# A change to a kernel

A Trainium2 kernel in raw Bass. Each change is traced through the code before it is run; then its result is given, and at the end why.

## The inputs

From the reference program:

~~~python
D_MODEL = 1024
BATCH = 1
SEQ = 1024
DEPTH = 1
CTX_LEN = 256
GRID_W = 64
HEAD_DIM = 128
N_HEADS_GDN = 4
N_HEADS_RET = 4
W_GDN = N_HEADS_GDN * HEAD_DIM
W_RET = N_HEADS_RET * HEAD_DIM
MIX_WIDTH = W_GDN + W_RET
IN_COLS = 4 * W_GDN + 4 * N_HEADS_GDN + 4 * W_RET
CONV_K = 5
CHUNK = 64
D_FF = ((8 * D_MODEL + 3 * 256 - 1) // (3 * 256)) * 256
ROPE_THETA = 10000.0
ROPE_SEQ_PAIRS = 16
ROPE_ROW_PAIRS = 24
ROPE_COL_PAIRS = 24
HALF = HEAD_DIM // 2
NORM_EPS = 1e-6
HEAD_DIM_2 = 64
ROPE_BASE = 10000.0
EPS = 1e-6
BLK = 128
A_HEADS = 8
A_KV_HEADS = 2
WINDOW = 128
SSM_HEADS = 16
SSM_HEADDIM = 64
SSM_INNER = SSM_HEADS * SSM_HEADDIM
SSM_GROUPS = 2
SSM_STATE = 128
SSM_CONV = 3
SSM_CHUNK = 128
SSM_BC = SSM_GROUPS * SSM_STATE
SSM_XBC = SSM_INNER + 2 * SSM_BC
C_HEADS = 8
C_KV_HEADS = 2
D_FF_2 = 2816
FFN_CONV = 3
A_Q_W = A_HEADS * HEAD_DIM_2
A_KV_W = A_KV_HEADS * HEAD_DIM_2
C_Q_W = C_HEADS * HEAD_DIM_2
C_KV_W = C_KV_HEADS * HEAD_DIM_2
def setup_inputs(seed=0):
    out = dict(first_inputs(seed))
    for name, value in second_inputs(seed + 1).items():
        if name != "x":
            out[name + "_2"] = value
    return out
def setup_inputs(seed=0):
    import zlib
    import numpy as np
    out = dict(_drawn_inputs(seed))
    spreads = {}
    factors = {'gdn_norm_g': 3.543,
     'ret_norm_g': 3.171,
     'ctx_2': 5.016,
     'norm1_2': 4.718,
     'norm2_2': 3.719,
     'a_sink_2': 8.0,
     'ssm_conv_b_2': 8.0,
     'ssm_D_2': 8.0,
     'ssm_norm_2': 7.468,
     'c_q_norm_2': 8.0,
     'c_k_norm_2': 8.0,
     'ffn_conv_b_2': 8.0}
    for name, (base, spread) in spreads.items():
        noise = np.random.default_rng([zlib.crc32(name.encode()), seed]).standard_normal(out[name].shape)
        drawn = base * np.exp(spread * noise) if base else spread * noise
        out[name] = jnp.asarray(drawn.astype(out[name].dtype))
    for name, factor in factors.items():
        out[name] = (out[name] * factor).astype(out[name].dtype)
    return out
~~~

## The kernel

This version passes the check below. Parts that the changes do not touch are left out, as marked.

~~~python
import numpy as np
D, CT, NL, TT = 1024, 256, 1024, 1280
NC, CX = 10, 2
DFF = 2816
NF = DFF // 128
LAT = [(0, 512), (512, 512)]
ALL = [(0, 256), (256, 512), (768, 512)]
EPS = 1e-6
QS = 128 ** -0.5
def const_tables():
    p = np.arange(128)
    i, j = p[:, None], p[None, :]
# ... lines 13 to 32 left out
    off, at = {}, 0
# ... lines 34 to 73 left out
    off, at = {}, 0
# ... lines 75 to 81 left out
def build(nc, io, out):
# ... lines 83 to 85 left out
    AF, OP = mybir.ActivationFunctionType, mybir.AluOpType
# ... lines 87 to 106 left out
        def after(self, *key):
            return self.sem, self.at.get(key, 0) if counting[0] else self.at[key]
        def now(self):
            return self.sem, self.n
# ... lines 111 to 128 left out
        def after(self, *key):
            return self.s.after(self.name, *key)
        def now(self):
            return self.s.now()
# ... lines 133 to 141 left out
        def then_inc(self, sem, by):
            return self
# ... lines 144 to 146 left out
        def wait_ge(self, sem, v):
            if counting[0] or v <= 0:
                return
            if self.met.get(sem.name, 0) < v:
                self.met[sem.name] = v
                self.q.wait_ge(sem, v)
        def matmul(self, o, l, r, start=True, stop=True):
            return Counted() if counting[0] else self.q.matmul(o, l, r, start=start, stop=stop)
# ... lines 155 to 158 left out
        def activation(self, o, i, f, **k):
            return Counted() if counting[0] else self.q.activation(o, i, f, **k)
        def ln_exp_table(self):
            if not counting[0]:
                self.q.preload_act_table_set("natural_log_exp_and_others")
# ... lines 164 to 166 left out
        def tensor_tensor(self, o, a, b, op):
            return Counted() if counting[0] else self.q.tensor_tensor(o, a, b, op)
        def tensor_scalar(self, o, a, s1, s2, *ops):
            return Counted() if counting[0] else self.q.tensor_scalar(o, a, s1, s2, *ops)
        def stt(self, o, a, s, b, op0, op1):
            return Counted() if counting[0] else self.q.scalar_tensor_tensor(o, a, s, b, op0, op1)
# ... lines 173 to 184 left out
        def dma_start(self, o, i):
            return Counted() if counting[0] else self.q.dma_start(o, i)
# ... lines 187 to 191 left out
        def take(self, *key):
            i = len(self.order)
            assert self.place.setdefault(key, i) == i, key
            self.order.append(key)
            return self.bufs[i % len(self.bufs)]
        def freed(self, *key):
            i = self.place[key] - len(self.bufs)
            if i < 0:
                return self.left_by(self.prior, self[key])
            return self.free.get(self.order[i], []) if counting[0] else self.free[self.order[i]]
# ... lines 202 to 212 left out
        def give(self, key, *evs):
            self.free[key] = list(evs)
# ... lines 215 to 228 left out
        for st in stages:
# ... lines 230 to 235 left out
    NSLOT = 2
    slots = Ring([sb(f"wslot{i}", [8 * 256]) for i in range(NSLOT)])
    slot_in = [Sem(f"w{i}", 16) for i in range(NSLOT)]
    sqr = Ring([sb(f"sq{i}", [512]) for i in range(3)])
    bank = [ctx.enter_context(nc.psum_tensor(f"bank{i}", [128, 512], f32)) for i in range(8)]
# ... lines 241 to 245 left out
    def P(n, a=0, b=None):
        o, e = poff[n]
        return par[:, o + a:(e if b is None else o + b)]
    ident, ones = C("ident"), C("ones")
    def eps(times):
        i = (1, 64, 128).index(times)
        return C("eps", i, i + 1)
    hs = [slice(x * 128, (x + 1) * 128) for x in range(4)]
# ... lines 254 to 260 left out
        for ev in slots.freed(*key):
            e.wait_ge(*ev)
        for j, (w, k0, nk, c0, wd, at) in enumerate(parts):
            src = w[k0 * 128:(k0 + nk) * 128, c0:c0 + wd].rearrange("(t p) m -> p t m", p=128)
            e.dma_start(v[:, 0:nk, at:at + wd], src).then_inc(slot_in[i](*key, j, j == len(parts) - 1), 16)
    def loaded(*key, parts=1):
        return slot_in[slots.place.get(key, 0) % NSLOT].after(*key, parts - 1, True)
# ... lines 268 to 284 left out
        def act(self, e):
            e.activation(self.scv[:, :, 0], P(self.cname), AF.Silu).then_inc(self.st.act("sc0"), 1)
            e.activation(self.scv[:, :, 1], P(self.xname), AF.Silu).then_inc(self.st.act("sc"), 1)
# ... lines 288 to 312 left out
                e.tensor_copy(self.rows[g % 2], banks[self.nm, g][0:2, 0:256]).then_inc(st.dve("row", g), 1)
# ... lines 314 to 335 left out
        def pool(self, e, n):
            for t in n:
                if t == 0:
                    self.fetch(e, 0)
                    self.fetch(e, 1)
                if t + 2 < len(self.todo):
                    self.fetch(e, t + 2)
                v = self.aw[t][:, :].rearrange("p (k m) -> p k m", m=128)
                e.wait_ge(*self.aw_in[t % 3].after(t))
                ada, _, w = self.todo[t]
                e.tensor_tensor(v, v, ada.scv[:, :, w].unsqueeze(2).to_broadcast([128, 8, 128]), OP.mult).then_inc(self.st.pool("p", t), 1)
# ... lines 347 to 360 left out
        def pe(self, e, t):
            t -= 1
            if 0 <= t < len(self.todo):
                b = self.bk.take("ada", t)
                for ev in self.bk.freed("ada", t):
                    e.wait_ge(*ev)
                e.wait_ge(*self.st.dve.after("r", t))
                e.matmul(b[:, 0:1], self.acc[t][:, :], ones[:, 0:1]).then_inc(self.st.pe("c", t), 1)
                self.acc.give((t,), self.st.pe.now())
    class Rms:
        def __init__(self, st, nm, x, nk, rngs, inv, rstd, banks, first=0, ring=sqr, adder=None):
# ... lines 372 to 379 left out
        def square(self, e, n0, n, ks=range(8)):
# ... lines 381 to 385 left out
        def root(self, e, n0, n):
            r = self.rstd[:, n0:n0 + n]
            e.wait_ge(*self.st.pe.after(self.nm, "sum", n0, self.nk - 1))
            e.activation(r, self.banks[self.nm, n0][:, 0:n], AF.Ln, scale=self.inv, bias=eps(1)).then_inc(self.st.act(self.nm, "ln", n0), 1)
            self.banks.give((self.nm, n0), self.st.act.now())
            e.wait_ge(*self.st.act.now())
            e.activation(r, r, AF.Exp, scale=-0.5).then_inc(self.st.act(self.nm, "rs", n0), 1)
# ... lines 393 to 400 left out
        def adds(self, e, ks=range(1, 8)):
            for n0, n in self.rngs:
                for k in ks:
                    sq, was = self.ring[self.nm, n0, k][:, 0:n], self.ring[self.nm, n0, k - 1][:, 0:n]
                    e.wait_ge(*self.st.act.after(self.nm, "sq", n0, k))
                    e.wait_ge(*(self.adder.after(self.nm, "sq", n0, k - 1) if k > 1 else self.st.act.after(self.nm, "sq", n0, 0)))
                    e.tensor_tensor(sq, sq, was, OP.add).then_inc(self.adder(self.nm, "sq", n0, k), 1)
# ... lines 408 to 423 left out
        def dve(self, e, i):
            st, gs, (n0, n), w = self.st, self.gs, self.rngs[i], self.which[i]
            e.wait_ge(*st.dve.after(self.nm, "gs", w))
            for k in range(0, 8, 2):
                a = self.h(k, n0, n)
                e.wait_ge(*self.units[n0, k].after(self.nm, "u", n0, k))
                e.tensor_scalar(a, a, gs[:, w * 8 + k:w * 8 + k + 1], self.shift(k, w), OP.mult, OP.add).then_inc(st.dve(self.nm, "h", n0, k), 1)
        def act(self, e, i):
            (n0, n), w = self.rngs[i], self.which[i]
            e.wait_ge(*self.st.dve.after(self.nm, "gs", w))
            for k in range(1, 8, 2):
                a = self.h(k, n0, n)
                e.wait_ge(*self.units[n0, k].after(self.nm, "u", n0, k))
                e.activation(a, a, AF.Identity, scale=self.gs[:, w * 8 + k:w * 8 + k + 1], bias=self.shift(k, w)).then_inc(self.st.act(self.nm, "h", n0, k), 1)
# ... lines 438 to 462 left out
        def act(e):
            e.ln_exp_table()
            e.wait_ge(*d.after(nm, "abs"))
            e.activation(ex, ex, AF.Exp, scale=-1.0).then_inc(a(nm, "exp"), 1)
            e.wait_ge(*d.after(nm, "u"))
            e.activation(q, u, AF.Ln).then_inc(a(nm, "ln"), 1)
# ... lines 469 to 484 left out
    row = sb("row", [512])
# ... lines 486 to 498 left out
        n0, n = ALL[i]
# ... lines 500 to 566 left out
        for n0, n in ALL:
# ... lines 568 to 633 left out
        for ev in bk_p.freed("kk", c):
# ... lines 635 to 710 left out
            e.tensor_tensor(R2[:, :, j + 1:16, 0:w], R2[:, :, j + 1:16, 0:w], t, OP.add).then_inc(d("row", B, j), 1)
# ... lines 712 to 795 left out
        at = (6 + CT if m < 4 else 2 if n0 == 0 else 6) + n0
# ... lines 797 to 800 left out
        for n0, n in ALL:
# ... lines 802 to 851 left out
                product(e, b[:, 0:n], [(wtile(s, k, m % 2 * 128), h1(k, n0, n)) for k in range(8)]).then_inc(gp.pe("mm", m, n0), 1)
# ... lines 853 to 882 left out
        for n0, n in ALL:
# ... lines 884 to 1090 left out
        for ev in gp.ends() + [hs_out.after("out"), ks_out.after("out")]:
# ... lines 1092 to 1109 left out
    def gs_pe(e):
# ... lines 1111 to 1145 left out
        def ks(s):
# ... lines 1147 to 1299 left out
                e.tensor_copy(o[:, :], b[:, :]).then_inc(gs.dve("S", s, d), 1)
# ... lines 1301 to 1401 left out
    class Gate:
        def __init__(self, nm, col, h, y, gname, there, ready):
            self.st, self.nm, self.col, self.h, self.y, self.gname, self.there, self.ready = Stage(nm), nm, col, h, y, gname, there, ready
            self.sq = sb("sq" + nm, [4 * NL])
# ... lines 1406 to 1413 left out
        def act(self, e):
# ... lines 1415 to 1420 left out
            def root(x):
                rst = self.rsts.take("r", x)
                for ev in self.rsts.freed("r", x):
                    e.wait_ge(*ev)
                e.ln_exp_table()
                for n0, n in LAT:
                    e.wait_ge(*st.pe.after("norm", x, n0))
                    e.activation(rst[:, n0:n0 + n], self.bk["norm", x, n0][:, 0:n], AF.Ln, scale=1.0 / 128, bias=eps(1)).then_inc(st.act("ln", x, n0), 1)
                    self.bk.give(("norm", x, n0), st.act.now())
                for n0, n in LAT:
                    e.wait_ge(*st.act.after("ln", x, n0))
                    e.activation(rst[:, n0:n0 + n], rst[:, n0:n0 + n], AF.Exp, scale=-0.5).then_inc(st.act("rs", x, n0), 1)
# ... lines 1433 to 1461 left out
                    product(e, b[:, 0:n], [(wtile(s, k, m % 2 * 128), self.h(k, CT + n0, n)) for k in range(8)]).then_inc(st.pe("mm", m, n0), 1)
# ... lines 1463 to 1498 left out
    gg1.bk, gg1.tiles = bk_r, at1
# ... lines 1500 to 1516 left out
        for i, (n0, n) in enumerate([ALL[1], ALL[2], ALL[0]]):
# ... lines 1518 to 1576 left out
            product(e, b[:, 0:n], [(wtile(s, k, m % 2 * 128), hb(k, n0, n)) for k in range(8)]).then_inc(rp.pe("mm", *t), 1)
# ... lines 1578 to 1670 left out
            e.tensor_tensor(rp_dst(*t), rtmp[t[:3]][:, 0:n], tn[:, 0:n], OP.add).then_inc(rp.dve("sum", *t), 1)
# ... lines 1672 to 1695 left out
    rs = Stage("rs", rp)
# ... lines 1697 to 1758 left out
                e.tensor_copy(nxt[:, :], b[:, :]).then_inc(rs.dve("S", c, d), 1)
# ... lines 1760 to 1816 left out
    def rg_pe(e):
        barrier(e, rs)
        for x in range(4):
            for n0, n in LAT:
# ... lines 1821 to 1823 left out
                e.matmul(b[:, 0:n], ones, yl[:, gg2.at(x, n0, n)]).then_inc(rg.pe("mean", x, n0), 1)
        gg2.pe(e)
    def rg_dve(e):
        barrier(e, rs)
        for x in range(4):
            for n0, n in LAT:
                a = gg2.at(x, n0, n)
                e.wait_ge(*rg.pe.after("mean", x, n0))
                e.stt(yr[:, a], bk_g["mean", x, n0][:, 0:n], -1.0 / 128, yl[:, a], OP.mult, OP.add).then_inc(rg.dve("c", x, n0), 1)
# ... lines 1833 to 1839 left out
        for i, (n0, n) in enumerate(ALL[1:]):
# ... lines 1841 to 1844 left out
    class Split:
        def __init__(self, nm, n=2):
            self.ring = Ring([(sb(f"{nm}h{i}", [1024], f32r), sb(f"{nm}l{i}", [1024], f32r)) for i in range(n)])
        def parts(self, key, nk):
            return [t[:, 0:nk * 128].rearrange("p (t m) -> p t m", m=128) for t in self.ring[key]]
        def act(self, e, st, key, wkey, nk, m, nparts, before=()):
            self.ring.take(*key)
            for ev in self.ring.freed(*key):
                e.wait_ge(*ev)
            for ev in before:
                e.wait_ge(*ev)
            src = slots[wkey][:, :].rearrange("p (t m) -> p t m", m=256)[:, 0:nk, m:m + 128]
            e.wait_ge(*loaded(*wkey, parts=nparts))
            e.activation(self.parts(key, nk)[0], src, AF.Copy).then_inc(st.act("cut", *key), 1)
        def dve(self, e, st, key, wkey, nk, m, last):
            src = slots[wkey][:, :].rearrange("p (t m) -> p t m", m=256)[:, 0:nk, m:m + 128]
            hv, lv = self.parts(key, nk)
            e.wait_ge(*st.act.after("cut", *key))
# ... lines 1863 to 1870 stand in the diff
            ws = slice(k * 128, (k + 1) * 128)
            xh, xl = xs(k)
            e.matmul(o, wh[:, ws], xh, start=k == 0, stop=False)
            e.matmul(o, wh[:, ws], xl, start=False, stop=False)
            i = e.matmul(o, wl[:, ws], xh, start=False, stop=k == nk - 1)
        return i
# ... lines 1877 to 1881 left out
    def spread_row(e, rc, n0, n, b):
        for c in range(n // 128):
            i = e.matmul(b[:, hs[c]], rc[:, n0 // 128 + c:n0 // 128 + c + 1].to_broadcast([128, 128]), ident)
        return i
    class SumSq:
        def __init__(self, nm, x, rc, there):
            self.st, self.x, self.rc, self.there = Stage(nm, sums[0].st if sums else None), x, rc, there
            sums.append(self)
        def act(self, e, k, n0, n):
            sq = sqr.take(self, n0, k)
            for ev in sqr.freed(self, n0, k):
                e.wait_ge(*ev)
# ... lines 1894 to 1921 stand in the diff
            return self.st.pe.after("row", n0)
    class SumSq2(SumSq):
        def pe_tile(self, e, k, n0, n):
            if k == 0 and n0 == 0:
                e.wait_ge(*fn.dve.after("g2"))
                e.matmul(bank[6][:, 0:16], ident, C("offF", 112, 128), start=True, stop=False).then_inc(self.st.pe("zero"), 1)
            e.wait_ge(*self.st.act.after("sq", n0, k))
            for c in range(4):
                at = (n0 // 128 + c) * 2
                i = e.matmul(bank[6][:, at:at + 2], sqr[self, n0, k][:, hs[c]], gf2[:, k * 2:k * 2 + 2], start=False, stop=k == 7 and at == 14)
            i.then_inc(self.st.pe("sum", n0, k), 1)
            sqr.give((self, n0, k), self.st.pe.now())
    class OutProj:
        def __init__(self, nm, w, y, x, gate, sp2):
            self.st, self.nm, self.w, self.y, self.x, self.gate = Stage(nm), nm, w, y, x, gate
# ... lines 1937 to 1947 left out
        def act(self, e):
            for k in range(8):
                for n0, n in LAT:
                    e.activation(self.yh[:, k * NL + n0:k * NL + n0 + n], self.y(k, n0, n), AF.Copy).then_inc(self.st.act("y", k, n0), 1)
                if k == 0:
                    self.cut_act(e, 0)
            for j in range(8):
                if j < 7:
                    self.cut_act(e, j + 1)
                for n0, n in LAT:
                    self.sp2.act(e, j, n0, n)
            self.sp2.act_root(e)
        def dve(self, e, x_ready, prep=lambda e, j: None):
            for k in range(8):
                for n0, n in LAT:
                    a = slice(k * NL + n0, k * NL + n0 + n)
                    e.wait_ge(*self.st.act.after("y", k, n0))
                    e.tensor_tensor(self.yl[:, a], self.y(k, n0, n), self.yh[:, a].bitcast(f32), OP.subtract).then_inc(self.st.dve("y", k, n0), 1)
# ... lines 1966 to 1977 left out
        def pe(self, e):
            todo = [(j, n0, n) for j in range(8) for n0, n in LAT]
            for i, (j, n0, n) in enumerate(todo):
                b = self.bk.take("mm", self.nm, j, n0)
                for ev in self.bk.freed("mm", self.nm, j, n0):
                    e.wait_ge(*ev)
                e.wait_ge(*self.st.dve.after("cut", self.nm, j))
                wh, wl = self.split.ring[self.nm, j]
                product3(e, b[:, 0:n], wh, wl, lambda k: self.xs(k, n0, n), 8,
                         lambda k: [self.st.dve.after("y", k, n0)]).then_inc(self.st.pe("mm", j, n0), 1)
                if n0:
                    self.split.ring.give((self.nm, j), self.st.pe.now())
            self.sp2.pe(e)
        def pool(self, e):
            for j in range(8):
                for n0, n in LAT:
                    self.sp2.pool(e, j, n0, n)
    x1 = sb("x1", [8 * NL])
# ... lines 1996 to 2005 left out
    def op1_sp(e):
        op1.sp(e, (0, 1))
        barrier(e, gg2.st)
        e.dma_start(x1[:, :].rearrange("p (k t) -> p k t", t=NL), io["xT"]).then_inc(x1_in("in"), 16)
# ... lines 2010 to 2021 left out
    FP = 4
    class Ffn:
        def __init__(self, nm, split, ups, down, x, gate, mv, gname, ss_in, conv):
# ... lines 2025 to 2039 left out
            self.ada, self.tiles = None, []
            for f0 in range(0, NF, FP):
                nf = min(FP, NF - f0)
                self.tiles += [("u", f, w) for f in range(f0, f0 + nf) for w in range(2)]
                self.tiles += [("d", f0, m) for m in range(8)]
        def wkey(self, t):
            kind, f, m = t
            return (self.nm, kind, f) if kind == "u" else (self.nm, kind, f, m // 2)
        def sp(self, e):
            for t in self.tiles:
                kind, f, m = t
                if kind == "u" and m == 0:
                    load(e, self.wkey(t), [(self.ups[0][0], 0, 8, self.ups[0][1] + f * 128, 128, 0), (self.ups[1][0], 0, 8, self.ups[1][1] + f * 128, 128, 128)])
                elif kind == "d" and m % 2 == 0:
# ... lines 2054 to 2063 stand in the diff
            for n0, n in LAT:
                for k in range(8):
                    e.wait_ge(*self.st.dve.after("t", k, n0))
                    e.activation(self.hi[:, k * NL + n0:k * NL + n0 + n], self.tr[k, n0][:, 0:n], AF.Identity, bias=self.shift(k)).then_inc(self.st.act("h", k, n0), 1)
        def norm_dve(self, e):
            d = self.st.dve
            e.stt(gs1[:, 0:8], self.mv[:, 32:40, 0], 1.0, P(self.gname), OP.add, OP.mult).then_inc(d("gs"), 1)
            def low(k, n0, n):
                a = slice(k * NL + n0, k * NL + n0 + n)
                e.wait_ge(*self.st.act.after("h", k, n0))
                e.stt(self.lo[:, a], self.tr[k, n0][:, 0:n], self.shift(k), self.hi[:, a].bitcast(f32), OP.add, OP.subtract).then_inc(d("l", k, n0), 1)
                self.tr.give((k, n0), d.now())
            for n0, n in LAT:
                e.wait_ge(*d.after("gs"))
                e.wait_ge(*self.ss_in.rs(n0))
                for k in range(8):
# ... lines 2080 to 2082 left out
                    e.stt(tmp[:, 0:n], self.x(k, n0, n), gs1[:, k:k + 1], self.ss_in.row(n0)[:, 0:n], OP.mult, OP.mult).then_inc(d("t", k, n0), 1)
                    if k:
                        low(k - 1, n0, n)
                low(7, n0, n)
# ... lines 2087 to 2092 stand in the diff
                    b = self.bk.take(t, n0)
                    for ev in self.bk.freed(t, n0):
                        e.wait_ge(*ev)
                    e.wait_ge(*st.dve.after("cut", *t))
                    wh, wl = self.split.ring[t]
                    if kind == "u":
                        product3(e, b[:, 0:n], wh, wl, lambda k: self.hs(k, n0, n), nk, lambda k: [st.dve.after("l", k, n0)]).then_inc(st.pe("mm", t, n0), 1)
                    else:
                        product3(e, b[:, 0:n], wh, wl, lambda k: self.as_(k, n0, n), nk, lambda k: [st.pool.after("a", f + k, n0)]).then_inc(st.pe("mm", t, n0), 1)
                self.split.ring.give(t, st.pe.now())
                if self.ada:
                    self.ada.pe(e, self.tiles.index(t))
                if kind == "d" and f + FP >= NF and m >= 2 and not self.conv:
# ... lines 2106 to 2112 stand in the diff
        def act(self, e):
            st = self.st
            pf, pb = (poff["ffn_conv_w_2"][0], poff["ffn_conv_b_2"][0]) if self.conv else (0, 0)
            def keep(f, n0, n, src):
                a = slice(f % FP * NL + n0, f % FP * NL + n0 + n)
                if f >= FP:
                    e.wait_ge(*st.pe.after("mm", ("d", f // FP * FP - FP, 7), 512))
                e.wait_ge(*st.dve.after("up", f, n0))
                e.activation(self.ah[:, a], src, AF.Copy).then_inc(st.act("a", f, n0), 1)
            for i, t in enumerate(self.tiles):
# ... lines 2123 to 2129 stand in the diff
                        continue
                    b = self.bk[t, n0]
                    if m:
                        keep(f, n0, n, self.gacc[f,][:, n0:n0 + n] if self.conv else self.szr[f, n0][:, 0:n])
                    elif self.conv:
# ... lines 2135 to 2143 left out
                        if n0:
# ... lines 2145 to 2148 left out
                            e.activation(acc[:, :], raw[:, 0:NL], AF.Identity, scale=par[:, pf + f:pf + f + 1], bias=par[:, pb + f:pb + f + 1]).then_inc(st.act("tap", f), 1)
                            e.wait_ge(*st.dve.after("tap", f, 2))
                            e.activation(acc[:, :], acc[:, :], AF.Silu).then_inc(st.act("silu", f), 1)
                    else:
                        sz = self.szr.take(f, n0)
                        for ev in self.szr.freed(f, n0):
                            e.wait_ge(*ev)
# ... lines 2156 to 2166 stand in the diff
                kind, f, m = t
                if i + 1 < len(self.tiles):
                    self.cut_dve(e, self.tiles[i + 1])
                if self.ada:
                    self.ada.dve(e, i)
                if kind == "u" and m == 0:
                    if self.conv:
                        raw, acc = self.graw[f,], self.gacc[f,]
                        e.wait_ge(*st.act.after("tap", f))
                        for j in (1, 2):
                            e.stt(acc[:, :], raw[:, j:j + NL], par[:, pf + j * 22 + f:pf + j * 22 + f + 1], acc[:, :], OP.mult, OP.add).then_inc(st.dve("tap", f, j), 1)
# ... lines 2178 to 2184 stand in the diff
                        e.wait_ge(*st.act.after("silu", *((f,) if self.conv else (f, n0))))
                        e.wait_ge(*st.pe.after("mm", t, n0))
                        e.tensor_tensor(a, a, b[:, 0:n], OP.mult).then_inc(st.dve("up", f, n0), 1)
                    else:
                        a = self.x(m, n0, n)
                        e.wait_ge(*st.pe.after("mm", t, n0))
                        if f:
                            e.wait_ge(*st.dve.after("x", f - FP, m, n0))
                        elif self.ada:
# ... lines 2194 to 2199 stand in the diff
                for i in range(2):
                    e.memset(self.graw.bufs[i][:, :], 0.0).then_inc(st.pool("pad", i), 1)
            if self.ada:
                e.wait_ge(*st.dve.after("l", 7, 512))
                self.ada.pool(e, [0])
            for i, (kind, f, m) in enumerate(self.tiles):
                for n0, n in LAT if kind == "u" and m else ():
                    a = slice(f % FP * NL + n0, f % FP * NL + n0 + n)
                    src = self.gacc[f,][:, n0:n0 + n] if self.conv else self.szr[f, n0][:, 0:n]
                    e.wait_ge(*st.act.after("a", f, n0))
                    e.tensor_tensor(self.al[:, a], src, self.ah[:, a].bitcast(f32), OP.subtract).then_inc(st.pool("a", f, n0), 1)
                    if not self.conv:
                        self.szr.give((f, n0), st.pool.now())
                if self.conv and kind == "u" and m:
# ... lines 2214 to 2226 stand in the diff
    ffn1 = Ffn("ffn1", sp_f, [(io["w_ffn_in"], 0), (io["w_ffn_in"], DFF)], io["w_ffn_out"], X1, lambda m: ad1.mv[:, 40 + m, 0:1],
               ad1.mv, "norm_ffn_g", op1.sp2, False)
    ad2 = Ada("ad2", io["w_mod_2"], "b_mod_2", "c_2", "c_ctx_2", mod2, sc2, None, [], None)
# ... lines 2230 to 2233 left out
    def ffn1_act(e):
        barrier(e, op1.st, op1.sp2.st)
        ad2.act(e)
        ffn1.cut_act(e, ffn1.tiles[0])
# ... lines 2238 to 2267 left out
    def fn_g2(e):
        g2 = gf2[:, :].rearrange("p (k w) -> p k w", w=2)
        e.tensor_copy(g2[:, :, 0], ones[:, 0:8]).then_inc(fn.dve("g1"), 1)
        e.tensor_tensor(g2[:, :, 1], P("final_g"), P("final_g"), OP.mult).then_inc(fn.dve("g2"), 1)
# ... lines 2272 to 2274 left out
        S = bank[6][:, 0:16].rearrange("p (c w) -> p c w", w=2)
# ... lines 2276 to 2285 left out
        for n0, n in LAT:
# ... lines 2287 to 2292 left out
    def fn_act(e):
# ... lines 2294 to 2296 left out
        def root(r, s, key):
            e.activation(r, s, AF.Ln, scale=1.0 / D, bias=eps(1)).then_inc(a("ln", key), 1)
            e.wait_ge(*a.now())
            e.activation(r, r, AF.Exp, scale=-0.5).then_inc(a(key), 1)
# ... lines 2301 to 2303 left out
        def squares(ks):
            for k in ks:
                sq = sqr.take("cx", k)
# ... lines 2307 to 2315 left out
        for n0, n in ALL[1:] + ALL[:1]:
# ... lines 2317 to 2340 left out
    xs, BT, Bt, CTm = rb("xs", [NC * 512]), rb("BT", [TT]), rb("Bt", [NC * 128]), rb("CTm", [NL])
    def c32(t):
        return t[:, :].rearrange("p (c x) -> p c x", x=32)
    class SsmProj:
# ... lines 2345 to 2433 left out
                    product(e, b[:, 0:n], [(wtile(s, k, j % 2 * 128), hv2(k, n0, n)) for k in range(8)]).then_inc(st.pe("mm", f, n0), 1)
# ... lines 2435 to 2444 left out
        def act(self, e):
# ... lines 2446 to 2459 left out
            for j, f in enumerate(self.tiles):
# ... lines 2461 to 2484 left out
                bias = par[:, self.cb + f:self.cb + f + 1]
# ... lines 2486 to 2542 left out
        def pool(self, e):
            st = self.st
            barrier(e, *self.before)
            e.wait_ge(*xs_out.after(7))
            for i in range(2):
                e.memset(self.raws.bufs[i][:, :], 0.0).then_inc(st.pool("pad", i), 1)
            f = 8 + self.g
            acc = self.accs["acc", f]
            e.wait_ge(*st.act.after("silu", f))
            e.tensor_copy(BT[:, 0:256], acc[:, 0:256]).then_inc(st.pool("BT", 0), 1)
            e.tensor_copy(BT[:, 256:TT], acc[:, 258:1282]).then_inc(st.pool("BT", 1), 1)
    r64 = "p (x n) -> p x n"
    class SsmScan:
# ... lines 2556 to 2586 left out
        def parts(self, st, c):
# ... lines 2588 to 2638 left out
        def pe(self, e):
# ... lines 2640 to 2666 left out
            def inside(i):
# ... lines 2668 to 2674 left out
                for h in range(8):
                    for m in (i - 1, i):
                        last = e.matmul(b[:, h * 64:(h + 1) * 64], self.Mx[m][:, h * 128:(h + 1) * 128],
# ... lines 2678 to 2799 left out
        def pool(self, e):
# ... lines 2801 to 2829 left out
                    e.tensor_tensor(self.yc(c), self.yc(c), self.ys[s, d][:, :], OP.add).then_inc(st.pool("add", s, d), 1)
                    self.ys.give((s, d), st.pool.now())
            def step(i):
                if i < 18:
                    s, d = self.todo[i]
                    if s:
                        c = order[d][s]
                        col = self.col(c, d)
                        hv = self.H[d][:, :].rearrange(r64, n=64)
# ... lines 2839 to 2895 left out
        for i, (m, n0, n) in enumerate(ZB):
# ... lines 2897 to 2904 left out
        for kind, m in tiles:
# ... lines 2906 to 2917 left out
        kind, m = ZT[t]
        sp_z.act(e, sz, (kind, m), (kind + "0", m // 2), 8, m % 2 * 128, 1)
    def cut_dve(e, t):
        kind, m = ZT[t]
        sp_z.dve(e, sz, (kind, m), (kind + "0", m // 2), 8, m % 2 * 128, m % 2 and t > 1)
    def sz_pe(e):
        barrier(e, sc_[1].st)
        for t, (kind, m) in enumerate(ZT):
            for n0, n in LAT:
# ... lines 2927 to 2935 left out
                wh, wl = sp_z.ring[kind, m]
# ... lines 2937 to 2954 left out
        for n0, n in LAT:
# ... lines 2956 to 2965 left out
        for t, (kind, m) in enumerate(ZT[0:8]):
# ... lines 2967 to 2997 left out
        for i, (m, n0, n) in enumerate(OB):
# ... lines 2999 to 3007 left out
        for n0, n in LAT:
# ... lines 3009 to 3013 left out
        for i, (m, n0, n) in enumerate(ZB):
# ... lines 3015 to 3038 left out
        for i, (m, n0, n) in enumerate(OB):
# ... lines 3040 to 3051 left out
    class Merge:
# ... lines 3053 to 3094 left out
        def pe(self, e):
            st, bk = self.st, self.bk
            barrier(e, *self.before)
            for m, n0, n in self.blocks:
# ... lines 3099 to 3105 left out
                else:
                    e.wait_ge(*st.dve.after("cut", self.nm, m))
                    wh, wl = self.split.ring[self.nm, m]
# ... lines 3109 to 3176 left out
    class AttGroup:
        def __init__(self, at, g, before):
# ... lines 3179 to 3212 left out
            tiles, later = self.tiles(), range(self.early + 1, 8)
# ... lines 3214 to 3226 left out
        def gate(self, b):
            return self.g * 4 + b // 2, b % 2 * 512
        def gate_early_pe(self, e, b):
# ... lines 3230 to 3236 left out
            wh, wl = sp_z.ring[self.nm, "g", m]
# ... lines 3238 to 3284 left out
        def cut_act(self, e, kind, m, of=None):
            self = of or self
            key, wkey, at = self.cut_of(kind, m)
            sp_z.act(e, self.cut_stage(kind, m), key, wkey, 8, at, 2 if kind == "k" else 1)
        def cut_dve(self, e, kind, m, of=None):
            self = of or self
            key, wkey, at = self.cut_of(kind, m)
# ... lines 3292 to 3315 left out
        def lags(self, j):
            ln, lr = (None, j - 1) if self.win else (j - 1, j - 2)
# ... lines 3318 to 3320 left out
        def item_pe(self, e, t):
# ... lines 3322 to 3327 left out
            wh, wl = sp_z.ring[self.nm, kind, m]
# ... lines 3329 to 3335 left out
        def operands(self, e):
            last = self.items[-1]
# ... lines 3338 to 3363 left out
        def proj_act(self, e):
# ... lines 3365 to 3368 left out
            for j in range(len(self.items) + 3):
# ... lines 3370 to 3395 left out
                if tr:
                    kind, m, n0, n = tr
                    src = self.fqs[tr] if self.turns(tr) else self.raws[tr]
# ... lines 3399 to 3407 left out
        def proj_dve(self, e):
            st, bk = self.sj, self.bk
            for j in range(len(self.items) + 3):
# ... lines 3411 to 3414 left out
                if tr:
                    kind, m, n0, n = tr
                    l0 = n0 - CT
                    src = self.raws[tr]
                    if self.turns(tr):
                        src = self.fqs.take(*tr)
# ... lines 3421 to 3475 left out
        def tiles(self):
# ... lines 3477 to 3483 left out
        def pe(self, e):
            st = self.st
            def maxima(n, i):
                xs, ks, kn, _ = self.maxima(n)[i]
# ... lines 3488 to 3500 left out
            def scores(n, j, c):
# ... lines 3502 to 3512 left out
                last = j == len(self.chunks(n)) - 1
                if last and not self.win:
                    self.Q2.give((n,), st.pe.now())
            def av(n, j, c):
                last = j == len(self.chunks(n)) - 1
# ... lines 3518 to 3567 left out
        def dve(self, e):
            st, d = self.st, self.st.dve
            def maxima(n, i):
                xs, ks, kn, at = self.maxima(n)[i]
# ... lines 3572 to 3631 left out
            def put(n):
                b, r = self.bo[n,], self.rr[n,]
                e.wait_ge(*d.after("r", n))
                for x in range(2):
                    o = self.at.y[x * 64:x * 64 + 64, self.g * 2 * NL:(self.g * 2 + 2) * NL].rearrange("p (m n) -> p m n", n=NL)[:, :, n * 128:(n + 1) * 128]
                    v, w = (a[0:64, :].rearrange("p (m x n) -> p m x n", x=2, n=128)[:, :, x, :] for a in (b, r))
                    e.tensor_tensor(o, v, w, OP.mult).then_inc(d("y", n, x), 1)
                self.bo.give((n,), d.now())
                self.rr.give((n,), d.now())
# ... lines 3641 to 3733 left out
    class Attention:
# ... lines 3735 to 3779 left out
        def v_tokens(self, e):
            bk = self.groups[0].bk
            for c0, nn in ((0, 2), (2, 4), (6, 4)):
                e.wait_ge(*self.sv.pe.after("vt", c0))
                for g in range(2):
                    e.wait_ge(*self.st.pool.after("one", g))
                    src = bk["vt", c0][:, 0:nn * 128].rearrange("p (c x) -> p c x", x=128)[:, :, g * 64:g * 64 + 64]
# ... lines 3787 to 3789 left out
        def v_low(self, e):
            bk = self.groups[0].bk
            for c0, nn in ((0, 2), (2, 4), (6, 4)):
                e.wait_ge(*self.sv.act.after("v", c0, 1))
                for g in range(2):
                    src = bk["vt", c0][:, 0:nn * 128].rearrange("p (c x) -> p c x", x=128)[:, :, g * 64:g * 64 + 64]
# ... lines 3796 to 3808 left out
        def pe(self, e):
            if self.win:
                e.wait_ge(*sz.dve.after("hc"))
            e.wait_ge(*self.sv.dve.after("cut", "v", self.br))
            wh, wl = sp_z.ring["v", self.br]
            for n0, n in ALL:
                b = self.bk.take("v", n0)
                for ev in self.bk.freed("v", n0):
                    e.wait_ge(*ev)
                product3(e, b[:, 0:n], wh, wl, h_halves(n0, n), 8).then_inc(self.st.pe("v", n0), 1)
            sp_z.ring.give(("v", self.br), self.st.pe.now())
            for gr in self.groups:
                gr.proj_pe(e)
                gr.operands(e)
                gr.pe(e)
# ... lines 3824 to 3897 left out
    def X2r(k, n0, n):
        return x2[:, k * NL + n0:k * NL + n0 + n]
# ... lines 3900 to 3905 left out
    ffn2 = Ffn("ffn2", sp_f2, [(io["ffn_w_gate_2"], 0), (io["ffn_w_up_2"], 0)], io["ffn_w_down_2"], X2r, lambda m: ad2.mv[:, 40 + m, 0:1],
               ad2.mv, "norm2_2", op2.sp2, True)
    ln = Stage("ln")
    def op2_pool(e):
        barrier(e, mg2.st)
        e.wait_ge(*xs_out.after(7))
        e.dma_start(x2[:, :], io["xspill"]).then_inc(x2_in("in"), 16)
# ... lines 3913 to 3916 left out
    def op2_dve(e):
        barrier(e, mg2.st)
        def norm(e, j):
            for n0, n in LAT:
                a = X2r(j, n0, n)
                e.wait_ge(*ln.pe.after("row", n0))
                e.stt(a, a, P("final_g", j, j + 1), bank[7 - n0 // 512][:, 0:n], OP.mult, OP.mult).then_inc(ln.dve("x1", j, n0), 1)
            e.wait_ge(*ln.dve.now())
        op2.dve(e, lambda: x2_in.after("in"), norm)
    def op2_pe(e):
        barrier(e, mg2.st)
        for n0, n in LAT:
            spread_row(e, rn1, n0, n, bank[7 - n0 // 512]).then_inc(ln.pe("row", n0), 1)
        op2.pe(e)
    def ffn2_act(e):
        barrier(e, op2.st, op2.sp2.st)
        ffn2.cut_act(e, ffn2.tiles[0])
        ffn2.norm_act(e)
        ffn2.act(e)
    def ffn2_dve(e):
# ... lines 3937 to 3955 stand in the diff
                e.wait_ge(*ln.dve.after("x", k, n0))
                e.dma_start(out[:, k, n0:n0 + n], X2r(k, n0, n)).then_inc(out_sem("x", k, n0), 16)
        e.wait_ge(*out_sem.after("x", 7, 512))
# ... lines 3959 to 4008 left out
    def dve(e):
# ... lines 4010 to 4023 left out
        att1.dve(e)
        mg1.dve(e)
        att2.dve(e)
# ... lines 4027 to 4033 stand in the diff
        gs_pool(e)
        gate1_pool(e)
        rp_pool(e)
# ... lines 4037 to 4112 left out
def kernel(**inputs):
# ... lines 4114 to 4118 left out
    io = {n: nc.dram_tensor("in_" + n, v.shape, _mybir.dt.from_np(v.dtype), kind="ExternalInput").ap() for n, v in arrays.items()}
    io["xspill"] = nc.dram_tensor("xspill", (128, 8 * NL), _mybir.dt.float32, kind="Internal").ap()
    for n in ("kspill", "vspill"):
        io[n] = nc.dram_tensor(n, (TT, 512), _mybir.dt.float32, kind="Internal").ap()
    io["kks"] = nc.dram_tensor("kks", (TT, 512), _mybir.dt.float32, kind="Internal").ap()
    io["gcT"] = nc.dram_tensor("gcT", (80, 128), _mybir.dt.float32, kind="Internal").ap()
    io["acsT"] = nc.dram_tensor("acsT", (320, 128), _mybir.dt.float32, kind="Internal").ap()
    io["gspill"] = nc.dram_tensor("gspill", (128, 8 * NL), _mybir.dt.float32, kind="Internal").ap()
    io["hspill"] = nc.dram_tensor("hspill", (128, 8 * TT), _mybir.dt.float32, kind="Internal").ap()
    io["mspill"] = nc.dram_tensor("mspill", (128, 8 * NL), _mybir.dt.float32, kind="Internal").ap()
    io["zspill"] = nc.dram_tensor("zspill", (128, 8 * NL), _mybir.dt.float32, kind="Internal").ap()
# ... lines 4130 to 4134 left out
~~~

## The check

Each version is built for the chip and then run in the instruction-level simulator with its race detector on. The run must end, and the outputs must be finite and agree with the reference within bounds. A version can fail by a data race, a semaphore race, a deadlock, NaN or inf, wrong values, a read of memory that it has not written, or a refusal by the build. The simulator fills memory that was never written with NaN and refuses most reads of bytes that still belong to an earlier tile.

## Change 1, to the kernel above

~~~diff
--- before.py
+++ after.py
@@ -1863,8 +1863,11 @@
             e.tensor_tensor(lv, src, hv.bitcast(f32), OP.subtract).then_inc(st.dve("cut", *key), 1)
             if last:
                 slots.give(wkey, st.dve.now())
-    def product3(e, o, wh, wl, xs, nk, before=None):
+    def product3(e, o, wh, wl, xs, nk, before=None, between=()):
         for k in range(nk):
+            for at, put in between:
+                if at == k:
+                    put()
             if before:
                 for ev in before(k):
                     e.wait_ge(*ev)
@@ -1894,28 +1897,40 @@
             e.wait_ge(*self.there(k, n0))
             e.activation(sq[:, 0:n], self.x(k, n0, n), AF.Square).then_inc(self.st.act("sq", n0, k), 1)
         def pool(self, e, k, n0, n):
-            if k:
+            if 0 < k < 7:
                 sq, was = sqr[self, n0, k][:, 0:n], sqr[self, n0, k - 1][:, 0:n]
                 e.wait_ge(*self.st.act.after("sq", n0, k))
                 e.wait_ge(*(self.st.pool.after("sq", n0, k - 1) if k > 1 else self.st.act.after("sq", n0, 0)))
                 e.tensor_tensor(sq, sq, was, OP.add).then_inc(self.st.pool("sq", n0, k), 1)
                 sqr.give((self, n0, k - 1), self.st.pool.now())
+        def pe_sum(self, e, n0):
+            e.wait_ge(*self.st.pool.after("sq", n0, 6))
+            e.wait_ge(*self.st.act.after("sq", n0, 7))
+            for c in range(4):
+                o = bank[6][:, n0 // 128 + c:n0 // 128 + c + 1]
+                e.matmul(o, sqr[self, n0, 6][:, hs[c]], ones[:, 0:1], start=True, stop=False)
+                i = e.matmul(o, sqr[self, n0, 7][:, hs[c]], ones[:, 0:1], start=False, stop=True)
+            i.then_inc(self.st.pe("sum", n0), 1)
+            for k in (6, 7):
+                sqr.give((self, n0, k), self.st.pe.now())
+        def pe_row(self, e, n0):
+            e.wait_ge(*self.st.act.after("rs", n0))
+            spread_row(e, self.rc, n0, 512, self.row(n0)).then_inc(self.st.pe("row", n0), 1)
         def pe(self, e):
             for n0, n in LAT:
-                e.wait_ge(*self.st.pool.after("sq", n0, 7))
-                for c in range(4):
-                    i = e.matmul(bank[6][:, n0 // 128 + c:n0 // 128 + c + 1], sqr[self, n0, 7][:, hs[c]], ones[:, 0:1])
-                i.then_inc(self.st.pe("sum", n0), 1)
-                sqr.give((self, n0, 7), self.st.pe.now())
-            e.wait_ge(*self.st.act.after("rs"))
+                self.pe_sum(e, n0)
             for n0, n in LAT:
-                spread_row(e, self.rc, n0, n, self.row(n0)).then_inc(self.st.pe("row", n0), 1)
+                self.pe_row(e, n0)
+        def root(self, e, n0):
+            a = self.rc[:, n0 // 128:n0 // 128 + 4]
+            e.wait_ge(*self.st.pe.after("sum", n0))
+            e.activation(a, bank[6][:, n0 // 128:n0 // 128 + 4], AF.Ln, scale=1.0 / D, bias=eps(1)).then_inc(self.st.act("ln", n0), 1)
+            e.wait_ge(*self.st.act.now())
+            e.activation(a, a, AF.Exp, scale=-0.5).then_inc(self.st.act("rs", n0), 1)
         def act_root(self, e):
             e.ln_exp_table()
-            e.wait_ge(*self.st.pe.after("sum", 512))
-            e.activation(self.rc[:, :], bank[6][:, 0:8], AF.Ln, scale=1.0 / D, bias=eps(1)).then_inc(self.st.act("ln"), 1)
-            e.wait_ge(*self.st.act.now())
-            e.activation(self.rc[:, :], self.rc[:, :], AF.Exp, scale=-0.5).then_inc(self.st.act("rs"), 1)
+            for n0, n in LAT:
+                self.root(e, n0)
         def row(self, n0):
             return bank[7 - n0 // 512]
         def rs(self, n0):
@@ -2054,10 +2069,81 @@
                     load(e, self.wkey(t), [(self.down, f, min(FP, NF - f), m * 128, 256, 0)])
         def nk(self, t):
             return 8 if t[0] == "u" else min(FP, NF - t[1])
+        def last(self, t):
+            return self.conv and t[0] == "d" and t[1] + FP >= NF
+        def quad(self, m):
+            nk = NF - self.tiles[-1][1]
+            at = slice(m % 4 * nk * 128, (m % 4 + 1) * nk * 128)
+            return [b[:, at] for b in self.split.ring["quad", m // 4]]
         def cut_act(self, e, t):
-            self.split.act(e, self.st, t, self.wkey(t), self.nk(t), t[2] % 2 * 128, 2 if t[0] == "u" else 1)
+            if not self.last(t):
+                self.split.act(e, self.st, t, self.wkey(t), self.nk(t), t[2] % 2 * 128, 2 if t[0] == "u" else 1)
+            elif t[2] % 4 == 0:
+                self.split.ring.take("quad", t[2] // 4)
+                for ev in self.split.ring.freed("quad", t[2] // 4):
+                    e.wait_ge(*ev)
+                for m in range(t[2], t[2] + 4):
+                    k = ("d", t[1], m)
+                    src = slots[self.wkey(k)][:, :].rearrange("p (t m) -> p t m", m=256)[:, 0:self.nk(k), m % 2 * 128:m % 2 * 128 + 128]
+                    e.wait_ge(*loaded(*self.wkey(k), parts=1))
+                    e.activation(self.quad(m)[0].rearrange("p (t m) -> p t m", m=128), src, AF.Copy).then_inc(self.st.act("cut", *k), 1)
         def cut_dve(self, e, t):
-            self.split.dve(e, self.st, t, self.wkey(t), self.nk(t), t[2] % 2 * 128, t[2] % 2)
+            if not self.last(t):
+                self.split.dve(e, self.st, t, self.wkey(t), self.nk(t), t[2] % 2 * 128, t[2] % 2)
+            elif t[2] % 4 == 0:
+                for m in range(t[2], t[2] + 4):
+                    k = ("d", t[1], m)
+                    src = slots[self.wkey(k)][:, :].rearrange("p (t m) -> p t m", m=256)[:, 0:self.nk(k), m % 2 * 128:m % 2 * 128 + 128]
+                    hv, lv = (b.rearrange("p (t m) -> p t m", m=128) for b in self.quad(m))
+                    e.wait_ge(*self.st.act.after("cut", *k))
+                    e.tensor_tensor(lv, src, hv.bitcast(f32), OP.subtract).then_inc(self.st.dve("cut", *k), 1)
+                    if m % 2:
+                        slots.give(self.wkey(k), self.st.dve.now())
+        def last_pe(self, e):
+            st, f, ss = self.st, self.tiles[-1][1], self.ss
+            for n0, n in LAT:
+                for m in range(8):
+                    t = ("d", f, m)
+                    b = self.bk.take(t, n0)
+                    for ev in self.bk.freed(t, n0):
+                        e.wait_ge(*ev)
+                    e.wait_ge(*st.dve.after("cut", *t))
+                    wh, wl = self.quad(m)
+                    product3(e, b[:, 0:n], wh, wl, lambda k: self.as_(k, n0, n), NF - f, lambda k: [st.pool.after("a", f + k, n0)]).then_inc(st.pe("mm", t, n0), 1)
+                    if n0 and m == 2:
+                        ss.pe_sum(e, 0)
+                    if n0 and m == 5:
+                        ss.pe_row(e, 0)
+            ss.pe_sum(e, 512)
+            ss.pe_row(e, 512)
+        def last_act(self, e):
+            for n0, n in LAT:
+                for m in range(8):
+                    self.ss.act(e, m, n0, n)
+                    if n0 and m == 2:
+                        self.ss.root(e, 0)
+                    if m == 7 and not n0:
+                        e.ln_exp_table()
+            self.ss.root(e, 512)
+        def last_dve(self, e, scale):
+            st, f = self.st, self.tiles[-1][1]
+            done = 0
+            for n0, n in LAT:
+                for m in range(8):
+                    t, a = ("d", f, m), self.x(m, n0, n)
+                    b = self.bk[t, n0]
+                    e.wait_ge(*st.pe.after("mm", t, n0))
+                    e.wait_ge(*st.dve.after("x", f - FP, m, n0))
+                    e.stt(a, b[:, 0:n], self.gate(m), a, OP.mult, OP.add).then_inc(st.dve("x", f, m, n0), 1)
+                    self.bk.give((t, n0), st.dve.now())
+                    if n0 and m == 6:
+                        scale(e, 0, n, range(2))
+            scale(e, 0, 512, range(2, 8))
+            scale(e, 512, 512, range(8))
+        def last_pool(self, e):
+            for n0, n in LAT:
+                for m in range(8):
+                    self.ss.pool(e, m, n0, n)
         def shift(self, k):
             return self.mv[:, 24 + k, 0:1]
         def norm_act(self, e):
@@ -2087,6 +2173,8 @@
         def pe(self, e):
             st = self.st
             for t in self.tiles:
+                if self.last(t):
+                    continue
                 kind, f, m = t
                 nk = self.nk(t)
                 for n0, n in LAT:
@@ -2106,7 +2194,7 @@
                     for n0, n in LAT:
                         self.ss.pe_tile(e, m - 2, n0, n)
             if self.conv:
-                self.ss.pe(e)
+                self.last_pe(e)
             for m in () if self.conv else (6, 7):
                 for n0, n in LAT:
                     self.ss.pe_tile(e, m, n0, n)
@@ -2123,7 +2211,7 @@
                 kind, f, m = t
                 if i + 1 < len(self.tiles):
                     self.cut_act(e, self.tiles[i + 1])
-                for n0, n in LAT:
+                for n0, n in () if self.last(t) else LAT:
                     if kind == "d":
                         if f + FP >= NF and m:
                             self.ss.act(e, m - 1, n0, n)
@@ -2156,11 +2244,11 @@
                         e.wait_ge(*st.pe.after("mm", t, n0))
                         e.activation(sz[:, 0:n], b[:, 0:n], AF.Silu).then_inc(st.act("silu", f, n0), 1)
                         self.bk.give((t, n0), st.act.now())
-            for n0, n in LAT:
+            if self.conv:
+                self.last_act(e)
+            for n0, n in () if self.conv else LAT:
                 self.ss.act(e, 7, n0, n)
-            if self.conv:
-                self.ss.act_root(e)
-        def dve(self, e):
+        def dve(self, e, scale=None):
             st = self.st
             pf = poff["ffn_conv_w_2"][0] if self.conv else 0
             for i, t in enumerate(self.tiles):
@@ -2178,7 +2266,7 @@
                             e.wait_ge(*st.dve.now())
                         self.graw.give((f,), st.dve.now())
                     continue
-                for n0, n in LAT:
+                for n0, n in () if self.last(t) else LAT:
                     b = self.bk[t, n0]
                     if kind == "u":
                         a = self.gacc[f,][:, n0:n0 + n] if self.conv else self.szr[f, n0][:, 0:n]
@@ -2194,6 +2282,8 @@
                             e.wait_ge(*self.ada.st.dve.after("mod", m))
                         e.stt(a, b[:, 0:n], self.gate(m), a, OP.mult, OP.add).then_inc(st.dve("x", f, m, n0), 1)
                     self.bk.give((t, n0), st.dve.now())
+            if self.conv:
+                self.last_dve(e, scale)
         def pool(self, e):
             st = self.st
             if self.conv:
@@ -2214,13 +2304,11 @@
                     self.gacc.give((f,), st.pool.now())
                 if self.ada and i + 1 < len(self.ada.todo):
                     self.ada.pool(e, [i + 1])
-                if kind == "d" and f + FP >= NF:
-                    if self.conv:
-                        for n0, n in LAT:
-                            self.ss.pool(e, m, n0, n)
-                    elif m % 2:
-                        e.wait_ge(*st.dve.after("x", f, m, 512))
-                        e.dma_start(io["xspill"][:, (m - 1) * NL:(m + 1) * NL], x1[:, (m - 1) * NL:(m + 1) * NL]).then_inc(xs_out(m), 16)
+                if kind == "d" and f + FP >= NF and not self.conv and m % 2:
+                    e.wait_ge(*st.dve.after("x", f, m, 512))
+                    e.dma_start(io["xspill"][:, (m - 1) * NL:(m + 1) * NL], x1[:, (m - 1) * NL:(m + 1) * NL]).then_inc(xs_out(m), 16)
+            if self.conv:
+                self.last_pool(e)
     fn = Stage("fn")
     cx_in, xs_out = Sem("cx", 16), Sem("xspill", 16)
     sp_f = Split("wf")
@@ -3937,19 +4025,19 @@
         barrier(e, op2.st, op2.sp2.st)
         ffn2.cut_dve(e, ffn2.tiles[0])
         ffn2.norm_dve(e)
-        ffn2.dve(e)
+        ffn2.dve(e, scale_dve)
     def ffn2_pe(e):
         barrier(e, op2.st, op2.sp2.st)
         ffn2.pe(e)
     def ffn2_pool(e):
         barrier(e, op2.st, op2.sp2.st)
         ffn2.pool(e)
-    def last_dve(e):
-        for n0, n in LAT:
-            e.wait_ge(*ffn2.ss.rs(n0))
-            for k in range(8):
-                a = X2r(k, n0, n)
-                e.stt(a, a, P("final_norm_2", k, k + 1), ffn2.ss.row(n0)[:, 0:n], OP.mult, OP.mult).then_inc(ln.dve("x", k, n0), 1)
+    def scale_dve(e, n0, n, ks):
+        e.wait_ge(*ffn2.ss.rs(n0))
+        for k in ks:
+            a = X2r(k, n0, n)
+            e.wait_ge(*ffn2.ss.st.act.after("sq", n0, k))
+            e.stt(a, a, P("final_norm_2", k, k + 1), ffn2.ss.row(n0)[:, 0:n], OP.mult, OP.mult).then_inc(ln.dve("x", k, n0), 1)
     def last_sp(e):
         for n0, n in LAT:
             for k in range(8):
@@ -4027,7 +4115,6 @@
         mg2.dve(e)
         op2_dve(e)
         ffn2_dve(e)
-        last_dve(e)
     def pool(e):
         a_pool(e)
         gp_pool(e)
~~~

### Trace

1. Hunks in order.
- product3: new parameter `between=()`; no caller passes it.
- SumSq.pool: adds only for `0 < k < 7`; ring `sqr` (3 slots).
- SumSq: new pe_sum (two matmuls per column of `bank[6]`), pe_row (`row(n0)`, bank 7 or 6), root per n0; keys "ln" and "rs" gain n0.
- Ffn: last, quad, cut_act and cut_dve with ring key ("quad", m//4); last_pe, last_act, last_dve, last_pool, n0-major.
- Ffn.pe, act, dve, pool: skip the last tiles, then call last_*.
- ffn2_dve passes scale_dve; the module's last_dve becomes scale_dve and its call is removed.

2. Numbers. NF = 2816/128 = 22 and FP = 4, so f0 = 0, 4, ..., 20. last(t) holds for ("d",20,0..7) of ffn2 only, with nk = 2. quad(m) takes columns m%4·256 up to (m%4+1)·256, so m = 3 ends at 1024, the width of the Split buffers. product3's `wh[:, ws]` reaches column 256 of that slice, in range. ScalarE writes hi and VectorE writes lo, all in SBUF.

3. Quad takes and weight slots. Can ScalarE stall for ever? The ring has 2 buffers. Quad 0 is taken at the tile ("u",21,1), and freed gives the PE event of ("u",21,0). It needs wkeys d0 and d1. d0 takes the slot of ("u",20), given at the DVE cut of ("u",20,1). d1 takes the slot of ("u",21), given at the DVE cut of ("u",21,1), which DVE issues at tile ("u",21,0) ahead of its taps; that cut needs only the ACT cut issued one tile earlier. Quad 1 is taken at ("d",20,3) and waits for the PE give after ("u",21,1), whose inputs are already issued. d2 and d3 wait for `slots.give` at m = 1 and 3 of cut_dve for quad 0, which DVE issues before last_dve. The chain has no cycle.

4. sqr ring in last_*. Order: (0,0..7) at places 0 to 7, (512,0..7) at places 8 to 15. (512,0) waits for the give of (0,5), made by pool at k = 6. (512,1) and (512,2) wait for (0,6) and (0,7), given in pe_sum(0), which PE issues after mm(512,2). pe_sum(0) waits for pool "sq" (0,6) and act "sq" (0,7), both independent of (512,1). mm(512,0..2) wait on bank frees from DVE "x" events. Every wait can be met.

5. sqr ring in OutProj and SumSq. Order is k-major: (0,0),(512,0),(0,1),(512,1),... Place i waits on place i−3: (512,1) on (0,0), given by pool(1,0); (0,7) at 14 on (512,5), given by pool(6,512); (512,7) at 15 on (0,6), now given by pe_sum(0). pe_sum(0) needs act "sq" (0,7), which ScalarE issues before (512,7). PE reaches `self.sp2.pe(e)` after its matmuls, whose cuts ScalarE issues earlier. Slots 12%3 = 0 and 14%3 = 2 differ, so (0,6) and (0,7) are both live for pe_sum(0); 13%3 = 1 and 15%3 = 0 serve pe_sum(512). No deadlock here.

6. Accumulation in pe_sum. Per column: `start=True` on sq6, then `start=False` on sq7, in sequence. The Trainium skill, page "PSUM — Partial Sum Buffer", states that a first matmul clears the written bits of the bank, not the data. Column c is finished before column c+1 starts, so no group stays open across another start. The sum is sq0..sq6 plus sq7, as before.

7. Bank 6 in SumSq.pe and act_root, used by op1.sp2 and op2.sp2. PE issues pe_sum(0), writing columns 0..3, increments "sum",0, and goes straight to pe_sum(512). That call waits only on `pool.after("sq", 512, 6)` and `act.after("sq", 512, 7)`, then writes `bank[6][:, 4:8]` on all 128 partitions. ScalarE, after square (512,7), runs ln_exp_table, then root(0): `e.wait_ge(*self.st.pe.after("sum", n0))` with n0 = 0, and reads `bank[6][:, 0:4]`. Does anything order that read against the matmuls of pe_sum(512)? PE waits on no "ln",0 event before them. ScalarE waits on "sum",0 only; the old act_root waited on `pe.after("sum", 512)`, and that wait is now met only at root(512). Both sides become ready right after square (512,7). The same PSUM page states that two engines on one bank and quadrant at once collide even at disjoint columns. The PE write and the ACT read of bank 6 are unordered: a bank conflict.

8. Byte overlap in that code. pe_row(512) writes `bank[6][:, 0:512]` after `act.after("rs", 512)`; "rs",512 follows the waits on `act.now()` behind both Ln reads. That overlap is ordered, so step 7 is a conflict by bank, not by byte.

9. Bank 6 in last_pe. pe_sum(0) after mm(512,2); root(0) after square (512,2); pe_row(0) waits for "rs",0 before pe_sum(512) is issued. Root(0) therefore precedes the second sum here. Root(0) needs sum(0), already needed for square (512,1). pe_row(0) writes bank 7, which DVE reads in scale(0,...) after `rs(0)`, the PE "row",0 event. DVE reaches that wait after x(512,6), whose matmul follows row(0) on PE. The banks of `self.bk` are set in lines left out.

10. scale_dve. It overwrites X2r(k, n0) in place after act "sq" (n0,k), so the square has read first. That square waited on `there`, whose definition for ffn2.ss is left out. scale(0, 2..8) reads bank 7 while pe_sum(512) writes bank 6: different banks. scale(512) reads bank 6 after "row",512. last_sp waits on `ln.dve.after("x", k, n0)`, all 16 keys still produced, last (7,512).

11. Removed waits and SumSq2. The skipped tiles carried waits on "mm" and on "x" of f−FP; last_dve repeats both. ffn1 has conv False, so last is false and its SumSq2.pe_tile path is unchanged; its pool is never called. The quad buffers are never given back, and no later take is printed.

12. Weighing. Steps 2 to 6 and 8 to 11 close. The riskiest remaining access is step 7: in op1, the first SumSq to run, ScalarE's Ln on `bank[6][:, 0:4]` has no semaphore against PE's matmuls into `bank[6][:, 4:8]`, and op2 repeats it. The values would be right if the accesses miss each other, so a pass stays possible if only byte overlap is caught. The forecast is a data race, a PSUM bank conflict on bank 6, met at op1.

Verdict before the run: it fails with a data race (chance of passing: 30 in 100).

### Result

The version failed with a data race.

~~~text
PsumBankConflict: PSUM bank conflict (core 0): PE WRITE(bank6) and the earlier Activation READ(bank6) both use PSUM bank 6, partitions 0-31, and nothing orders them: the earlier instruction is Activation instruction #895 and engine PE is only synchronized with Activation instructions through #894.
Prior Instruction I-2414 : ACT Activation out=[dt.float32@rcs0_set:[[8, 128], [1, 4]]] in=[dt.float32@bank6_set:[[512, 128], [1, 4]], dt.float32@cst_set+256:[[1798, 128], [1, 1]], 0.0009765625, 0] func=ActivationFunctionType.Ln  update:S[s_op1_ss_act]++1
Current Instruction I-16701 :  PE Matmult wait:S[s_op1_ss_act]>=16 out=[dt.float32@bank6_set+4:[[512, 128], [1, 1]]] in=[dt.float32@cst_set+128:[[1798, 128], [1, 1]], dt.float32@sq2_set:[[512, 128], [1, 128]]] start_tensor_calc=True stop_tensor_calc=False tile_size=(128, 128) tile_position=(0, 0) 
~~~

## Trying a fix

Step 7 found this fault. I-2414, ScalarE's #895, is root(0)'s Ln on `bank[6][:, 0:4]`. I-16701 is pe_sum(512)'s first matmul, at column 4; its wait for 16 covers the squares through #894. ScalarE must wait for both sums; `act_root` serves op1 and op2.

~~~diff
--- before.py
+++ after.py
@@ -1930,4 +1930,5 @@
         def act_root(self, e):
             e.ln_exp_table()
+            e.wait_ge(*self.st.pe.after("sum", 512))
             for n0, n in LAT:
                 self.root(e, n0)
~~~

Both Ln reads in `act_root` now follow every sum matmul. Meanwhile `pe_row(0)` writes bank 7, and `pe_row(512)` waits for "rs",512 before writing bank 6. The wait cannot deadlock, since pe_sum(512) needs only squares and adds issued earlier. `last_act` does not use `act_root`, and there `pe_row(0)` already orders the second sum after the first Ln. The remaining risk is a later fault in the new last tiles, which the run never reached. Chance of passing: 82 in 100.

The patched version passed the check.

The run confirms that the added wait closes the conflict and that the new last tiles pass; the patched version was not run on a chip. It is a cure. It gives up the overlap of the first root with the second sum; `pe_row(e, 0)` followed `pe_sum(e, 512)` on TensorE already. "ScalarE must wait for both sums" is too strong: a TensorE wait on "ln",0 ahead of `pe_sum(e, 512)` would also order the pair.

## Why change 1 failed

The Trainium skill, page "PSUM — Partial Sum Buffer", gives the rule: two engines on one bank and quadrant at once collide even at disjoint columns. Before the change, one Ln waited on `pe.after("sum", 512)`, behind all sum matmuls. That page reports status 1004 and mostly wrong data for the colliding reader, so a chip would be harmed whenever the two overlap (not run on a chip).

The trace in hindsight. Step 7 decided it. One detail is false: step 5 counts ring places from 0 and puts (512,6) in slot 1, but the message shows the first matmul of `pe_sum(512)` reading `sq2_set`, so the slots in op1 are shifted by one. The two squares that each sum reads still lie in different slots, so the conclusion of step 5 holds. The result settles the doubt in step 12: between two engines in PSUM the checker works by bank and partitions, not by byte overlap. Step 9 (banks of `self.bk`) and step 10 (`there` of ffn2.ss) rested on left-out lines and said so; step 3's slot order rested on `load`, partly left out, and step 11 on no later take being printed. The patched version passes with that code unchanged, which supports those closures in the simulator only.

To carry over. When one read of a PSUM bank is split into per-range reads that wait on earlier events, check every caller: each later matmul into the same bank and 32-partition quadrant must be ordered against each of those reads, before or after it, even when the columns are disjoint.
